# A change to a kernel

A Trainium2 kernel in raw Bass. Each change is traced through the code before it is run; then its result is given, and at the end why.

## The inputs

From the reference program:

~~~python
D_MODEL = 1024
BATCH = 1
SEQ = 512
DEPTH = 2
PLE_DIM = 256
HEAD_DIM = 64
N_Q_HEADS = 16
N_KV_HEADS = 4
Q_PER_KV = N_Q_HEADS // N_KV_HEADS
WINDOW = 128
BLOCK = 128
ROPE_THETA = 10000.0
ATT_Q = N_Q_HEADS * HEAD_DIM
ATT_KV = N_KV_HEADS * HEAD_DIM
RW_HEADS = 16
RW_HEAD = 64
RW_DIM = RW_HEADS * RW_HEAD
DECAY_RANK = 64
ICLR_RANK = 64
GATE_RANK = 160
RW_SHIFT_COLS = 3 * RW_DIM + DECAY_RANK + ICLR_RANK + GATE_RANK
D_IN = ATT_Q + 2 * ATT_KV + RW_SHIFT_COLS + 2 * D_MODEL
FFN_DIM = 2816
CONV_W = 3
NORM_EPS = 1e-6
GN_EPS = 64e-5
POOL_WINDOWS = (2, 4, 8, 16)
N_POOL_GROUPS = len(POOL_WINDOWS)
POOL_GROUP_DIM = D_MODEL // 8
POOL_DIM = N_POOL_GROUPS * POOL_GROUP_DIM
N_HEADS = D_MODEL // 128
QK_NOPE = 64
QK_ROPE = 32
V_DIM = 64
Q_LORA = 384
KV_LORA = 256
ATTN_DIM = N_HEADS * V_DIM
Q_BLOCK = 128
D_FF = 4 * D_MODEL
N_MOD = 6
EPS = 1e-6
IN_SPLITS = (POOL_DIM, Q_LORA, KV_LORA, QK_ROPE, D_MODEL, D_MODEL)
D_IN_2 = sum(IN_SPLITS)
def setup_inputs(seed=0):
    out = dict(first_inputs(seed))
    for name, value in second_inputs(seed + 1).items():
        if name != "x":
            out[name + "_2"] = value
    return out
def setup_inputs(seed=0):
    import zlib
    import numpy as np
    out = dict(_drawn_inputs(seed))
    spreads = {}
    factors = {'att_sinks': 4.512,
     'rw_gn_b': 5.179,
     'conv_b': 4.865,
     'ln1_g_2': 8.0,
     'ln2_g_2': 8.0,
     'b_ada_2': 6.409,
     'q_norm_g_2': 8.0,
     'w_uq_2': 5.505,
     'kv_norm_g_2': 8.0,
     'w_uk_2': 6.332,
     'pool_scale_2': 8.0,
     'final_g_2': 2.828}
    for name, (base, spread) in spreads.items():
        noise = np.random.default_rng([zlib.crc32(name.encode()), seed]).standard_normal(out[name].shape)
        drawn = base * np.exp(spread * noise) if base else spread * noise
        out[name] = __import__('jax').numpy.asarray(drawn.astype(out[name].dtype))
    for name, factor in factors.items():
        out[name] = (out[name] * factor).astype(out[name].dtype)
    return out
~~~

## The kernel

This version passes the check below. Parts that the changes do not touch are left out, as marked.

~~~python
from contextlib import ExitStack
import numpy as np
import concourse.bass as bass
from concourse import mybir
F32 = mybir.dt.float32
F32R = mybir.dt.float32r
I32 = mybir.dt.int32
BF16 = mybir.dt.bfloat16
ACT = mybir.ActivationFunctionType
ALU = mybir.AluOpType
AX = mybir.AxisListType
ADD, SUB, MUL, MAX = ALU.add, ALU.subtract, ALU.mult, ALU.max
P = 128
TOK = 512
BLK = 4
D = 1024
KD = D // P
LAYERS = 2
UNIT = 1024
RAW = 2
SLOTS = 3
# ... lines 22 to 25 left out
ADA, ADA_LAG, SUM_LAG = 2, 3, 4
ADA_W, ADA_K = 512, 2
# ... lines 28 to 44 left out
QT, KVT = 3, 2
FT2 = 4 * D // P
MODS = 48
# ... lines 48 to 71 left out
        self.at = {n: i + 1 for i, n in enumerate(names)}
# ... lines 73 to 79 left out
    return dict(zip(names, made)), sorted(m.num for m in made)
# ... lines 81 to 88 left out
def norm_square_act(act, s, b, name, i, src):
    if i >= 2:
        act.wait_ge(s[name + "_ss"], i - 1)
    act.activation(b["sq"][:, i % 2], src, ACT.Square).then_inc(s[name + "_sq"], 1)
def table_act(act, b, name, func):
    at = WARM.index(name)
    act.activation(b["warm"][:, at:at + 1], b["c"]("eps6"), func)
def norm_root_act(act, s, b, name, n, dim):
    rt = b["rtn" if name == "nx" else "rt"]
    act.wait_ge(s[name + "_ss"], n)
    act.activation(rt[:], b["ps"][:, b["norm_bank"], 0:BLK], ACT.Sqrt, scale=1.0 / dim, bias=b["c"]("eps6")) \
        .then_inc(s[name + "_rt"], 1)
def norm_act(act, s, b, name, src, n, dim, ready=None):
    for i in range(n):
        if ready:
            act.wait_ge(*ready(i))
        norm_square_act(act, s, b, name, i, src(i))
    norm_root_act(act, s, b, name, n, dim)
# ... lines 107 to 122 left out
def norm_sum_pe(pe, s, b, name, i, n):
    pe.wait_ge(s[name + "_sq"], i + 1)
    column_sums(pe, b, b["sq"][:, i % 2], i == 0, i == n - 1).then_inc(s[name + "_ss"], 1)
# ... lines 126 to 130 left out
        last = column_sums(pe, b, b["sq"][:, i % 2], False, i == KD - 1)
    last.then_inc(s[name + "_ss"], 1)
def norm_spread_pe(pe, s, b, name):
    if name != "n1":
        pe.wait_ge(s[name + "_rs"], 1)
    rt = b["rtn" if name == "n1" else "rt"]
    for c in range(BLK):
        last = pe.transpose(b["rstd"][:, c * P:(c + 1) * P], rt[:, c:c + 1].broadcast_to([P, P]), b["c"]("ident"))
    last.then_inc(s[name + "_sp"], 1)
def norm_pe(pe, s, b, name, n):
    for i in range(n):
        norm_sum_pe(pe, s, b, name, i, n)
    norm_spread_pe(pe, s, b, name)
def norm_dve(dve, s, name, b):
    dve.wait_ge(s[name + "_rt"], 1)
    dve.reciprocal(b["rt"][:], b["rt"][:]).then_inc(s[name + "_rs"], 1)
    dve.wait_ge(s[name + "_sp"], 1)
# ... lines 148 to 150 left out
def split_matmuls(pe, ps, left, right, n, start=True, stop=True):
    last = None
    for k in range(n):
        for i, (a, c) in enumerate(((0, 0), (0, 1), (1, 0))):
            last = pe.matmul(ps, left[a](k), right[c](k), start=start and k == 0 and i == 0,
                             stop=stop and k == n - 1 and i == 2)
    return last
def tiles_of(high, low):
    return (lambda k: high[:, k]), (lambda k: low[:, k])
def columns_of(unit, n, at=0, width=P, j=0, m=P):
    def part(x):
        w = x[:, at:at + n * width].rearrange("p (k n) -> p k n", k=n)
        return lambda k: w[:, k, j:j + m]
    return part(unit[0]), part(unit[1])
# ... lines 165 to 168 left out
class Ring:
    def __init__(self, s, b):
        self.s, self.b, self.u = s, b, 0
    def take(self, pe):
        slot = weight_slot(self.b, self.u)
# ... lines 174 to 177 left out
class HighParts:
    def __init__(self, s, b, freed):
        self.s, self.b, self.freed, self.u = s, b, freed, LEAD
    def upto(self, act, n):
        while self.u < min(n, len(self.freed) + self.b["leads"]):
            u = self.u
            act.wait_ge(self.s[f"w_in{u % RAW}"], 16 * (u // RAW))
            if u >= SLOTS:
                act.wait_ge(*self.freed[u - SLOTS])
            act.activation(self.b["Whi"][:, weight_slot(self.b, u)], self.b["raw"][:, raw_slot(self.b, u)], ACT.Copy).then_inc(self.s["w_hi"], 1)
            self.u += 1
    def around(self, act, u):
        self.upto(act, u + SLOTS)
def low_parts(pool, s, b, first, end, pieces=1):
    for u in range(max(first, LEAD), end):
        pool.wait_ge(s["w_hi"], u - LEAD + 1)
        slot = weight_slot(b, u)
# ... lines 195 to 198 left out
def stream_loads(sp, s, b, first, end, beside=None):
    for u in range(first, end):
        if u >= RAW + LEAD:
            sp.wait_ge(s["w_lo"], u - RAW - LEAD + 1)
        units, total = b["units"], b["units"].shape[0]
# ... lines 204 to 212 left out
def mods_dve(dve, s, b, m):
    g, kp = m // ADA_N, m % ADA_N
    sums, made = b["ps"][:, MOD_BANK], b["macc"][:, g % 2]
    w = b["ada"][:, m % ADA].rearrange("p (k n) -> p k n", k=ADA_K)
    dve.wait_ge(s[f"ada_in{m % ADA}"], 16 * (m // ADA + 1))
    if kp == ADA_N - 1 and g >= 2:
        dve.wait_ge(s["m_p"], 4 * (g - 1))
    for i in range(ADA_K):
        col = b["cact"][:, ADA_K * kp + i:ADA_K * kp + i + 1]
        if kp == 0 and i == 0:
            if m:
                dve.wait_ge(s["md_v"], ADA_K * m)
            dve.tensor_scalar(sums, w[:, i], col, None, MUL).then_inc(s["md_v"], 1)
        else:
            dve.wait_ge(s["md_v"], ADA_K * m + i)
            last = kp == ADA_N - 1 and i == ADA_K - 1
            dve.scalar_tensor_tensor(out=made if last else sums, in0=w[:, i], scalar=col, in1=sums, op0=MUL, op1=ADD) \
                .then_inc(s["md_v"], 1)
# ... lines 231 to 238 left out
def split_act(act, s, name, b, high, n, shift=None, extra=None):
    for i in range(n):
        if extra:
            extra(i)
        act.wait_ge(s[name + "_t"], i + 1)
        if shift:
            act.activation(high[:, i], b["t2"][:, i % 2], ACT.Identity, bias=shift(i)).then_inc(s[name + "_hi"], 1)
        else:
            act.activation(high[:, i], b["t2"][:, i % 2], ACT.Copy).then_inc(s[name + "_hi"], 1)
def split_dve(dve, s, name, b, make, high, low, n, shift=None):
    def tile(i):
        if i >= 2:
            dve.wait_ge(s[name + "_lo"], i - 1)
        make(i, b["t2"][:, i % 2]).then_inc(s[name + "_t"], 1)
    tile(0)
    for i in range(n):
        if i + 1 < n:
            tile(i + 1)
        dve.wait_ge(s[name + "_t"], i + 1)
        dve.wait_ge(s[name + "_hi"], i + 1)
        if shift:
            dve.scalar_tensor_tensor(out=low[:, i], in0=b["t2"][:, i % 2], scalar=shift(i), in1=high[:, i].bitcast(F32),
                                     op0=ADD, op1=SUB).then_inc(s[name + "_lo"], 1)
        else:
            dve.tensor_tensor(low[:, i], b["t2"][:, i % 2], high[:, i].bitcast(F32), SUB) \
                .then_inc(s[name + "_lo"], 1)
def scaled(dve, b, src, gain):
    return lambda i, dst: dve.scalar_tensor_tensor(out=dst, in0=src[:, i], scalar=gain(i), in1=b["rstd"][:], op0=MUL, op1=MUL)
# ... lines 267 to 273 left out
def angle_steps(dve, s, b, name, freq, names):
    tab = b["tab_" + name]
    ang, pos, turn, red = tab[:, 0], tab[:, 1].bitcast(I32), tab[:, 2], tab[:, 3]
    step = s[name + "_step"]
    for x in names:
        at = ANGLE(0, x)
# ... lines 280 to 294 left out
        elif x[0] in "bc":
# ... lines 296 to 307 left out
PREP_V = Steps("c0", "c1", "c2", "c3", "kkr", "cx", "big", "rn", "kk", "b", "na", "nr", "kf", "ks", "rk",
# ... lines 309 to 327 left out
POST_V = Steps("d", "rr", "rw", "yn", "ya", "o", "og", "yh", "yl")
# ... lines 329 to 340 left out
def shared_order():
# ... lines 342 to 363 left out
    banks, before, last = {}, {}, {}
# ... lines 365 to 367 left out
        elif key in START_BANK:
# ... lines 369 to 375 left out
        banks[key], before[key] = bank, last.get(bank)
        last[bank] = key
# ... lines 378 to 415 left out
    high, low = columns_of(ring.held, KD)
    at = n * part
    last = split_matmuls(pe, rwkv_bank(b, "g", p, x), (lambda k: high(at + k), lambda k: low(at + k)),
                         tiles_of(b["hh"][:, at:at + n], b["hl"][:, at:at + n]), n, start=part == 0, stop=part == parts - 1)
# ... lines 420 to 426 left out
    high, low = columns_of(ring.held, KD)
    at = n * part
    last = split_matmuls(pe, rwkv_bank(b, "q", i), (lambda k: high(at + k), lambda k: low(at + k)),
                         tiles_of(b["hh"][:, at:at + n], b["hl"][:, at:at + n]), n, start=part == 0, stop=part == parts - 1)
# ... lines 431 to 435 left out
def rwkv_lora_pe(pe, s, b, ring, p):
# ... lines 437 to 439 left out
    banks = [claim(pe, s, b, "g", p, y) for y in "wa"]
# ... lines 441 to 446 left out
    ps = claim(pe, s, b, "g", p, "g")
    if p:
        pe.wait_ge(s["front_a"], FRONT_A(p - 1, "trV"))
    split_matmuls(pe, ps, columns_of(w, 2, at=2 * P), tiles_of(b["loh"][:, 1:3], b["lol"][:, 1:3]), 2).then_inc(s["gemm_p"], 1)
# ... lines 451 to 458 left out
        last = pe.transpose(ps[:, c * P:(c + 1) * P], wide[:, c * P:(c + 1) * P], b["c"]("ident"))
# ... lines 460 to 465 left out
    ps = claim(pe, s, b, "ssq", p)
# ... lines 467 to 469 left out
    ps = claim(pe, s, b, "rn", p)
    pe.wait_ge(s["prep_v"], PREP_V(p, "rn"))
    head_spread(pe, ps, b["sqk"], b).then_inc(s["ssq_p"], 1)
def rwkv_turn_pe(pe, s, b, p, x):
    q = p % 2
    src, step = {"trA": (b["ar"][:, q, :, 0], "na"), "trB": (b["bh"], "bh"), "trK": (b["kh"], "kh"), "trV": (b["v"][:, q], "v")}[x]
# ... lines 476 to 493 left out
    ps = b["ps"][:, TR_BANK[x]]
    for c in range(BLK):
        blk = src[:, c] if x == "trA" else src[:, c * P:(c + 1) * P]
        last = pe.transpose(ps[:, c * P:(c + 1) * P], blk, b["c"]("ident"))
# ... lines 498 to 645 left out
    ps = claim(pe, s, b, "post", p, x)
    if x == "mean":
        pe.wait_ge(s["tail_v"], TAIL_V(p, "Y"))
        last = pe.matmul(ps, b["c"]("bd"), b["y"][:], start=True, stop=True)
    elif x == "var":
        pe.wait_ge(s["post_a"], POST_A(p, "sq"))
        last = head_sums(pe, ps, b["ysq"], b)
    else:
        pe.wait_ge(s["post_v"], POST_V(p, "rw"))
        last = head_spread(pe, ps, b["ysq"], b)
# ... lines 656 to 665 left out
        elif x in "wa":
# ... lines 667 to 699 left out
    ps = b["ps"][:, TR_BANK[x]]
# ... lines 701 to 769 left out
def rwkv_mix_dve(dve, s, b, p, names="rkv"):
    dst = {"r": b["r"][:], "k": b["k"][:], "v": b["v"][:, p % 2]}
    for x in names:
        j = "rkv".index(x)
        step = b["dz"][:, 2 if p == 0 and x == "r" else j]
# ... lines 775 to 795 left out
def rwkv_prep1_dve(dve, s, b, p):
    done = lambda x: dve.wait_ge(s["prep_v"], PREP_V(p, x))
# ... lines 798 to 802 left out
def rwkv_rn_dve(dve, s, b, p):
    done = lambda x: dve.wait_ge(s["prep_v"], PREP_V(p, x))
# ... lines 805 to 808 left out
def rwkv_prep2_dve(dve, s, b, p):
    done = lambda x: dve.wait_ge(s["prep_v"], PREP_V(p, x))
# ... lines 811 to 835 left out
def rwkv_prep3_dve(dve, s, b, p):
    done = lambda x: dve.wait_ge(s["prep_v"], PREP_V(p, x))
# ... lines 838 to 933 left out
def rwkv_out_dve(dve, s, b, p, names):
    done = lambda x: dve.wait_ge(s["post_v"], POST_V(p, x))
    ps = rwkv_bank(b, "post", p, "rr")
# ... lines 937 to 962 left out
def rwkv_pe(pe, s, b, ring):
    pair = [ring.take(pe) for _ in range(2)]
# ... lines 965 to 979 left out
    for p in range(PAIRS):
# ... lines 981 to 986 left out
        def amid(l):
# ... lines 988 to 1086 left out
def rwkv_dve(dve, s, b):
    def mixed(i):
        dve.wait_ge(s["lo_z"], i + 1)
        dve.tensor_tensor(b["dz"][:, i], b["zp"][:, i, 0:TOK], b["zp"][:, i, 1:TOK + 1], SUB).then_inc(s["lo_d"], 1)
# ... lines 1091 to 1093 left out
    def low(i):
        dve.wait_ge(s["lo_hi"], i + 1)
        dve.tensor_tensor(b["lol"][:, i], b["lo"][:, i], b["loh"][:, i].bitcast(F32), SUB).then_inc(s["lo_lo"], 1)
# ... lines 1097 to 1199 left out
def attention_pe(pe, s, b, ring):
    h = tiles_of(b["hh"], b["hl"])
# ... lines 1202 to 1206 left out
    for i in range(QEARLY, 10):
# ... lines 1208 to 1212 left out
        split_matmuls(pe, b["ps"][:, i % 4], columns_of(w, KD), h, KD).then_inc(s["qkv_p"], 1)
# ... lines 1214 to 1275 left out
def attention_act(act, s, b, high):
    for i in range(QEARLY, 10):
# ... lines 1278 to 1284 left out
        act.activation(b["zr"][:, i % 2], b["ps"][:, i % 4], ACT.Identity, scale=HD ** -0.5 if i < 8 else 1.0).then_inc(s["q_z"], 1)
# ... lines 1286 to 1288 left out
    for t in range(BLK):
        act.wait_ge(s["qkv_p"], 15 + t)
        act.activation(b["vtok"][:, t], b["ps"][:, t, 0:256], ACT.Copy).then_inc(s["v_z"], 1)
# ... lines 1292 to 1303 left out
    def out_high(m):
        act.wait_ge(s["pv_p"], 2 * m + 2)
        act.activation(b["aoh"][:, m], b["ps"][:, 6 + m % 2], ACT.Copy).then_inc(s["ao_hi"], 1)
    exps(0, 0)
    exps(0, 1)
    for m in range(PAIRS):
        for nn in range(2):
# ... lines 1311 to 1318 left out
            if nn:
                act.activation(b["PT"][:, 2], ps, ACT.Copy).then_inc(s["pt_a"], 1)
            else:
                act.activation(b["PT"][:, 0, 1:4:2], ps[:, 1:4:2], ACT.Copy).then_inc(s["pt_a"], 1)
    out_high(PAIRS - 1)
def attention_dve(dve, s, b):
# ... lines 1325 to 1346 left out
    def denominators(m):
# ... lines 1348 to 1350 left out
        dve.reciprocal(b["rd"][:, m], b["rd"][:, m]).then_inc(s["normp_v"], 1)
    def out_low(m):
        dve.wait_ge(s["ao_hi"], m + 1)
        dve.tensor_tensor(b["aol"][:, m], b["ps"][:, 6 + m % 2], b["aoh"][:, m].bitcast(F32), SUB).then_inc(s["ao_lo"], 1)
# ... lines 1355 to 1389 left out
def gated_pe(pe, s, b, ring, sources):
    for t in range(4):
        for i, (src, ready) in enumerate(sources):
            if t == 0 and ready:
                pe.wait_ge(*ready)
            for j in range(2):
# ... lines 1396 to 1399 left out
                split_matmuls(pe, b["ps"][:, 2 * i + j], columns_of(w, KD), src, KD).then_inc(s["gate_p"], 1)
def mixed_high_act(act, s, b, first, end):
    act.wait_ge(s["gate_p"], 8 * 3 + 4)
    for i in range(first, end):
        act.wait_ge(s["gate_v"], MIX_V(i // 2, f"m{i % 2}"))
        act.activation(b["hh"][:, i], b["mixed"][:, i], ACT.Copy).then_inc(s["mx_hi"], 1)
def mixed_low_dve(dve, s, b, first, end):
    for i in range(first, end):
        dve.wait_ge(s["mx_hi"], i + 1)
        dve.tensor_tensor(b["hl"][:, i], b["mixed"][:, i], b["hh"][:, i].bitcast(F32), SUB).then_inc(s["mx_lo"], 1)
def gated_act(act, s, b, high, unit, units, extra=None, amid=None):
    for t in range(4):
        if extra:
            extra(t)
        for i in range(4):
            if amid:
                amid(t, i)
# ... lines 1417 to 1423 left out
        for i in range(4, units):
            high.around(act, unit(t, i))
    mixed_high_act(act, s, b, KD - 2, KD)
def gated_dve(dve, s, b, out, extra=None):
    for t in range(4):
# ... lines 1429 to 1433 left out
            dve.wait_ge(s["gate_p"], 8 * t + 5 + i)
            dve.wait_ge(s["gate_a"], 4 * t + i + 1)
            dve.tensor_tensor(b["sg"][:, i], b["sg"][:, i], b["ps"][:, 4 + i], MUL).then_inc(s["gate_v"], 1)
        dve.wait_ge(s["gate_v"], MIX_V(t, "b1"))
# ... lines 1438 to 1445 stand in the diff
def split_pair(pe, ready, banks, units, b, done):
    for k in range(KD):
        pe.wait_ge(ready, k + 1)
        for ps, w in zip(banks, units):
            last = split_matmuls(pe, ps, columns_of(w, 1, at=k * P), tiles_of(b["hh"][:, k:k + 1], b["hl"][:, k:k + 1]), 1,
# ... lines 1451 to 1456 stand in the diff
            pair = [ring.take(pe) for _ in range(2)]
            split_pair(pe, ready, [b["ps"][:, i] for i in range(2)], pair, b, done)
        elif m >= 2:
            w = ring.take(pe)
# ... lines 1461 to 1464 left out
            split_product(pe, b["ps"][:, m % 4], w, b).then_inc(done, 1)
    summed_squares_pe(pe, s, b, name)
def copy_act(act, b, mm, copied, dst, high, first, after, n=8, func=ACT.Copy):
    for m in range(n):
        high.around(act, first + m)
# ... lines 1470 to 1476 stand in the diff
        dve.scalar_tensor_tensor(out=b["t2"][:, i % 2], in0=y[:, i], scalar=gain(i), in1=b["rstd"][:], op0=MUL, op1=MUL) \
# ... lines 1478 to 1483 stand in the diff
UP_A = Steps("ca", "cb")
UP_V = Steps("a1", "a2", "b1", "b2")
def ffn_order(tiles, part_units):
    order, at = [], []
# ... lines 1488 to 1502 left out
    return order, dict(zip(order, at)), u
# ... lines 1504 to 1508 left out
def down_pe(pe, s, b, ring, part, m, tiles):
# ... lines 1510 to 1512 left out
    if m == 0:
        pe.wait_ge(s["g_lo"], g + n)
    i = KD * part + m
    if tiles == FT and i < PAIRED:
        if i >= 2:
            pe.wait_ge(s["dn_v"], i - 1)
    elif i >= 3:
        pe.wait_ge(s["dn_v"], i - 2)
    right = [lambda k, x=x: x[:, (g + k) % GRING] for x in (b["gh"], b["gl"])]
    split_matmuls(pe, b["ps"][:, down_bank(i, tiles)], columns_of(w, n), right, n).then_inc(s["dn_p"], 1)
# ... lines 1523 to 1525 left out
def ffn_pe(pe, s, b, ring):
    for at, key in enumerate(FFN1[0]):
        if 0 <= at - SUM_LAG < MODS and (at - SUM_LAG) % ADA_N == ADA_N - 1:
            mods_pe(pe, s, b, (at - SUM_LAG) // ADA_N)
        if key[0] == "up":
            i, j = key[1:]
# ... lines 1532 to 1543 stand in the diff
            down_pe(pe, s, b, ring, key[1], key[2], FT)
            if key[2] == KD - 1:
                summed_squares_pe(pe, s, b, "n4")
        elif key[2] == 0:
            pe.wait_ge(s["mods_v"], 1)
            last_down_pe(pe, s, b, ring, FT)
def last_down_pe(pe, s, b, ring, tiles):
# ... lines 1551 to 1554 left out
    for first, end in ((0, early), (early, n)):
        pe.wait_ge(s["g_lo"], g + end)
        right = [lambda k, x=x: x[:, (g + first + k) % GRING] for x in (b["gh"], b["gl"])]
        for m in range(OPEN):
            i = KD * (parts - 1) + m
            if first == 0:
                held.append(ring.take(pe))
                pe.wait_ge(s["dn_v"], i - 2)
            left = [lambda k, x=x: x(first + k) for x in columns_of(held[m], n)]
            last = split_matmuls(pe, b["ps"][:, down_bank(i, tiles)], left, right, end - first, start=first == 0, stop=end == n)
            if end == n:
                last.then_inc(s["dn_p"], 1)
def ffn_act(act, s, b, high, first):
    def gelu(i):
        act.wait_ge(s["up_v"], UP_V(i, "a2"))
        act.activation(b["ps"][:, 2 * (i % 2)], b["acc"][:, 2 * (i % 2)], ACT.Gelu_apprx_tanh).then_inc(s["up_ge"], 1)
    def g_high(i):
        act.wait_ge(s["up_g"], i + 1)
        if i >= GRING:
            act.wait_ge(s["dn_p"], KD * ((i - GRING) // PART + 1))
        act.activation(b["gh"][:, i % GRING], b["ps"][:, 2 * (i % 2)], ACT.Copy).then_inc(s["g_hi"], 1)
    for key in FFN1[0]:
        high.around(act, first + FFN1[1][key])
        if key[0] == "up":
            i, j = key[1:]
# ... lines 1580 to 1592 stand in the diff
                g_high(i)
        elif key[1] == PARTS1 - 1:
            for m in (key[2] - 1,) if key[2] < KD - 1 else range(key[2] - 1, KD):
                if m >= 0:
                    act.wait_ge(s["dn_v"], KD * (PARTS1 - 1) + m + 1)
                    summed_square_act(act, s, b, "n4", m, b["yT"][:, m])
def down_dve(dve, s, b, part, m):
    i = KD * part + m
    dve.wait_ge(s["dn_p"], i + 1)
    ps = b["ps"][:, down_bank(i, FT)]
    if part == 0:
        dve.tensor_copy(b["yT"][:, m], ps).then_inc(s["dn_v"], 1)
    else:
        dve.tensor_tensor(b["yT"][:, m], b["yT"][:, m], ps, ADD).then_inc(s["dn_v"], 1)
def ffn_dve(dve, s, b):
    def product(i):
        dve.wait_ge(s["up_ge"], i + 1)
        dve.wait_ge(s["up_v"], UP_V(i, "b2"))
        bank = b["ps"][:, 2 * (i % 2)]
        dve.tensor_tensor(bank, bank, b["acc"][:, 2 * (i % 2) + 1], MUL).then_inc(s["up_g"], 1)
    def g_low(i):
        dve.wait_ge(s["g_hi"], i + 1)
        dve.tensor_tensor(b["gl"][:, i % GRING], b["ps"][:, 2 * (i % 2)], b["gh"][:, i % GRING].bitcast(F32), SUB).then_inc(s["g_lo"], 1)
    for at, key in enumerate(FFN1[0]):
        if at == MODS + SUM_LAG + 1:
            dve.wait_ge(s["m_p"], MODS)
            dve.tensor_copy(b["mods"][:, b["layer"]], b["ps"][:, b["norm_bank"], 0:MODS]).then_inc(s["mods_v"], 1)
        if key[0] == "down":
            down_dve(dve, s, b, key[1], key[2])
            if key[1] == PARTS1 - 1:
                square_sum_dve(dve, s, b, "n4", key[2] - 2)
            if at < MODS:
                mods_dve(dve, s, b, at)
# ... lines 1626 to 1645 stand in the diff
    out = [(s["lo_mm"], i + 1) for i in range(3)]
    for p in range(PAIRS):
        out += [(s["gemm_p"], GEMM(p, x)) for x in ("rkgv" if p else "krgv")]
    out += [(s["qkv_p"], i + 1) for i in range(10)] + [(s["qkv_p"], 14), (s["qkv_p"], 18)]
    out += [(s["gate_p"], i + 1) for i in range(32)]
    out += [(s["wo_p"], i + 1) for i in range(KD)]
    for key in FFN1[0]:
        out.append((s["up_p"], 2 * key[1] + key[2] + 1) if key[0] == "up" else (s["dn_p"], KD * key[1] + key[2] + 1))
    out += [(s["e_p"], 4), (s["e_p"], 8)] + [(s["pg_p"], i + 1) for i in range(KD)]
# ... lines 1655 to 1657 left out
AT_WO = AT_GATE + 32
AT_FFN = AT_WO + KD
AT_E = AT_FFN + FFN1[2]
AT_PG = AT_E + 2
UNITS1 = AT_PG + KD
def enter_layer(b, layer, units, next_units):
    b["layer"], b["units"], b["next_units"] = layer, units, next_units
    b["leads"] = LEAD if next_units is not None else 0
def leave_layer(b):
    total = b["units"].shape[0]
    b["slot0"], b["raw0"] = (b["slot0"] + total) % SLOTS, (b["raw0"] + total) % RAW
def first_block(nc, b, stream, stream_after, ple, ada, positions):
    names = ["tb2" + x for x in TABLE_SEMS] + ["tab_out", "n1_sp"] + \
# ... lines 1671 to 1677 stand in the diff
        def sb(into, name, *shape, dt=F32):
            b[name] = into.enter_context(nc.sbuf_tensor(name, [P, *shape], dt))
        sb(ctx, "hh", KD, TOK, dt=F32R)
        sb(ctx, "hl", KD, TOK, dt=F32R)
        b["p"] = lambda name, i: b["par"][:, b["layer"], PAR1[name] + i:PAR1[name] + i + 1]
        with ExitStack() as c:
            rwkv_buffers(c, nc, b)
        with ExitStack() as c:
            for name, *shape in (("t1", 2, TOK), ("t2", 2, TOK), ("sq", 2, TOK), ("sacc", TOK)):
                sb(c, name, *shape)
            with ExitStack() as c2:
                for name in ("aoh", "aol"):
                    sb(c2, name, KD, TOK, dt=F32R)
                with ExitStack() as c3:
                    for name, *shape in (("qk", 10, TOK), ("vtok", BLK, 256), ("zr", 2, TOK), ("sm", 3, 8, 256),
                                         ("PT", BLK, 4, P), ("top", PAIRS, 8, 3), ("parts", PAIRS, 8, 2), ("rd", PAIRS, 8)):
                        sb(c3, name, *shape)
# ... lines 1695 to 1700 left out
                    sb(c3, "sg", 4, TOK)
                    sb(c3, "tab_tb2", 4, TOK)
            with ExitStack() as c2:
                sb(c2, "yT", KD, TOK)
# ... lines 1705 to 1711 stand in the diff
                    sb(c3, "ph", 2, TOK, dt=F32R)
                    sb(c3, "pl", 2, TOK, dt=F32R)
                    sb(c3, "eT", KD, TOK)
        freed = freed_units1(s)
        assert len(freed) == UNITS1
        ffn_done = (s["dn_p"], KD * PARTS1)
        for layer in range(LAYERS):
            enter_layer(b, layer, stream[layer], stream[layer + 1] if layer + 1 < LAYERS else stream_after[0])
            with nc.Block() as block:
                @block.sync
                def _(sp):
                    sp.dma_start(b["park_x"], b["xT"][:]).then_inc(s["x_out"], 16)
# ... lines 1724 to 1726 left out
                    sp.dma_start(b["xT"][:], b["park_x"]).then_inc(s["x_back"], 16)
# ... lines 1728 to 1750 left out
                def _(pool):
# ... lines 1752 to 1761 left out
                    pool.wait_ge(s["p_hi"], 1)
                    pool.tensor_tensor(b["pl"][:], b["pT"][:], b["ph"][:].bitcast(F32), SUB).then_inc(s["p_lo"], 1)
                    low_parts(pool, s, b, AT_PG, AT_PG + 1)
                    for i in range(KD):
# ... lines 1766 to 1768 left out
                        pool.tensor_tensor(b["hl"][:, i], b["xT"][:, i], b["hh"][:, i].bitcast(F32), SUB).then_inc(s["h3_lo"], 1)
                    low_parts(pool, s, b, AT_PG + 2, UNITS1 + b["leads"])
                @block.tensor
                def _(pe):
                    ring = Ring(s, b)
                    h = tiles_of(b["hh"], b["hl"])
                    norm_spread_pe(pe, s, b, "n1")
                    rwkv_pe(pe, s, b, ring)
                    pe.wait_ge(s["post_a"], POST_A(PAIRS - 1, "sd"))
                    attention_pe(pe, s, b, ring)
                    gated_pe(pe, s, b, ring, ((h, None), (h, None), (tiles_of(b["aoh"], b["aol"]), (s["ao_lo"], PAIRS)),
                                              (tiles_of(b["yrh"], b["yrl"]), (s["y_back"], 32 * PAIRS))))
# ... lines 1781 to 1787 stand in the diff
                        if m % 4 == 0:
                            w = ring.take(pe)
                        if m == 0:
                            pe.wait_ge(s["p_lo"], 1)
                        if m >= 4:
                            pe.wait_ge(s["e_z"], m - 3)
                        split_matmuls(pe, b["ps"][:, m % 4], columns_of(w, 2, width=512, j=m % 4 * P), tiles_of(b["ph"], b["pl"]), 2) \
                            .then_inc(s["e_p"], 1)
                    pe.wait_ge(s["e_z"], 6)
                    project_pe(pe, s, b, ring, s["pg_p"], s["pg_z"], s["h3_lo"], "n5", (s["e_z"], KD))
                    norm_spread_pe(pe, s, b, "n5")
                    for i in range(KD):
                        norm_sum_pe(pe, s, b, "nx", i, KD)
                @block.scalar
                def _(act):
                    high = HighParts(s, b, freed)
                    high.upto(act, 2)
                    split_act(act, s, "h1", b, b["hh"], KD, extra=lambda i: high.upto(act, 3 if i == 5 else 2))
# ... lines 1806 to 1815 left out
                            act.wait_ge(s["tb2_sin"], 2)
                            act.dma_start(b["park_tab"][:, 1], b["tab_tb2"][:, 3]).then_inc(s["tab_out"], 16)
                    gated_act(act, s, b, high, lambda t, i: AT_GATE + 8 * t + i, 8, sines)
                    table_act(act, b, "n2", ACT.Sqrt)
                    def square_y(m):
# ... lines 1821 to 1829 stand in the diff
                    act.activation(b["ph"][:], b["pT"][:], ACT.Copy).then_inc(s["p_hi"], 1)
                    for m in range(KD):
                        high.around(act, AT_E + m // 4)
                        act.wait_ge(s["e_p"], m + 1)
                        act.activation(b["eT"][:, m], b["ps"][:, m % 4], ACT.Copy).then_inc(s["e_z"], 1)
                        act.wait_ge(s["res2"], 2 * m + 2)
                        act.activation(b["hh"][:, m], b["xT"][:, m], ACT.Copy).then_inc(s["h3_hi"], 1)
                    for m in range(KD):
# ... lines 1838 to 1845 left out
                        summed_square_act(act, s, b, "n5", m, b["yT"][:, m])
                    norm_root_act(act, s, b, "n5", 1, D)
                    norm_act(act, s, b, "nx", lambda i: b["xT"][:, i], KD, D, lambda i: (s["res3"], 2 * i + 2))
                @block.vector
                def _(dve):
                    dve.wait_ge(s["n1_sp"], 1)
                    split_dve(dve, s, "h1", b, scaled(dve, b, b["xT"], lambda i: b["p"]("mix_pre", i)), b["hh"], b["hl"], KD)
                    dve.wait_ge(s["zeroed"], 1)
                    rwkv_dve(dve, s, b)
                    attention_dve(dve, s, b)
                    gated_dve(dve, s, b, b["mixed"],
                              lambda t: angle_steps(dve, s, b, "tb2", "freq2", list(ANGLE.at)[(0, 5, 9, 15)[t]:(5, 9, 15, 15)[t]]))
                    for i in range(1, KD - 2):
# ... lines 1859 to 1867 stand in the diff
                    residual_dve(dve, s, b, s["res2"], b["yT"], lambda i: b["p"]("ffn_post", i))
                    for m in range(KD):
                        dve.wait_ge(s["pg_z"], m + 1)
                        dve.wait_ge(s["e_z"], m + 1)
                        dve.tensor_tensor(b["yT"][:, m], b["t1"][:, m % 2], b["eT"][:, m], MUL).then_inc(s["pg_v"], 1)
                        square_sum_dve(dve, s, b, "n5", m - 1)
                    norm_dve(dve, s, "n5", b)
                    residual_dve(dve, s, b, s["res3"], b["yT"], lambda i: b["p"]("ple", i))
# ... lines 1876 to 1881 left out
HEAD_SEMS = ["bada_v", "g1s", "z_p", "z_z", "kr_p", "kr_v", "q_p", "uq_z",
             "perm_p", "rope_v", "uv_p", "uv_z", "kr_g", "score_p", "soft_v", "soft_a", "tr_p", "pt_a", "pv_p",
             "pn_v", "ao_hi", "ao_lo", "pool_s", "pool_m", "pool_d", "pool_hi", "pool_lo", "pm_p", "pm_hi", "pm_lo",
             "gate_p", "gate_a", "gate_v", "wo_p", "res1", "g2s",
             "f1_p", "f1_a", "f1_v", "g_hi", "g_lo", "dn_p", "dn_v", "mx_hi", "mx_lo", "w_in0", "w_in1", "w_hi", "w_lo",
             *[n + x for n in ("h1", "cq", "ck", "h2") for x in SPLIT_SEMS]]
# ... lines 1888 to 1901 left out
def wide_gemm(pe, s, b, i, w, n, width, j):
    right = tiles_of(b["cqh"], b["cql"]) if n == QT else tiles_of(b["ckh"], b["ckl"])
    split_matmuls(pe, b["ps"][:, Q_BANK[i]], columns_of(w, n, width=width, j=j * P), right, n).then_inc(s["q_p"], 1)
def second_pe(pe, s, b):
    ring = Ring(s, b)
    norm_spread_pe(pe, s, b, "n1")
    pair = [ring.take(pe) for _ in range(2)]
    split_pair(pe, s["h1_lo"], [b["ps"][:, i] for i in range(2)], pair, b, s["z_p"])
    def z_tile(i):
# ... lines 1911 to 1913 left out
        split_product(pe, b["ps"][:, i % 4], w, b).then_inc(s["z_p"], 1)
# ... lines 1915 to 1959 left out
    for t in range(BLK):
        pe.wait_ge(*((s["uq_z"], copied(8 + t)) if t < 2 else (s["uv_z"], t - 1)))
        left = [lambda k, x=x: x[:, k, t * P:(t + 1) * P] for x in (b["ckh"], b["ckl"])]
        split_matmuls(pe, b["ps"][:, 4 + t % 2], left, tiles_of(*right), KVT).then_inc(s["uv_p"], 1)
# ... lines 1964 to 1992 left out
    for key in FFN2[0]:
        if key[0] == "up":
            i = key[1]
            if i == 0:
                pair = [ring.take(pe) for _ in range(2)]
# ... lines 1998 to 2003 left out
            split_product(pe, b["ps"][:, i % 4], w, b).then_inc(s["f1_p"], 1)
# ... lines 2005 to 2011 left out
def gated2_pe(pe, s, b, ring):
    for t in range(4):
        for i in range(4):
# ... lines 2015 to 2020 left out
                    split_matmuls(pe, b["ps"][:, 4 + g], columns_of(w, 1, at=g * P), tiles_of(b["poolh"][:, g:g + 1], b["pooll"][:, g:g + 1]), 1) \
# ... lines 2022 to 2025 left out
            split_product(pe, b["ps"][:, i], w, b).then_inc(s["gate_p"], 1)
        for i, src in enumerate((tiles_of(b["yph"], b["ypl"]), tiles_of(b["aoh"], b["aol"]))):
# ... lines 2028 to 2030 left out
            for j in range(2):
                if t:
                    pe.wait_ge(s["gate_v"], MIX_V(t - 1, "ab"[i] + str(j)))
                split_matmuls(pe, b["ps"][:, 4 + 2 * i + j], columns_of(w, 4, width=256, j=j * P), src, 4).then_inc(s["gate_p"], 1)
def second_act(act, s, b, freed):
    high = HighParts(s, b, freed)
    high.upto(act, 2)
    split_act(act, s, "h1", b, b["hh"], KD, lambda i: b["mod"][:, i:i + 1], extra=lambda i: high.upto(act, 3 if i == 5 else 2))
    def z_copy(i):
        high.around(act, i)
        act.wait_ge(s["z_p"], i + 1)
        if i == 5:
            act.activation(b["kr"][64:96], b["ps"][64:96, i % 4], ACT.Copy).then_inc(s["z_z"], 1)
        else:
            dst = b["cq"][:, i] if i < 3 else b["ckv"][:, i - 3] if i < 5 else b["u"][:, i - 6, 16:16 + TOK]
            act.activation(dst, b["ps"][:, i % 4], ACT.Copy).then_inc(s["z_z"], 1)
# ... lines 2047 to 2066 left out
    for i in range(10):
        high.around(act, Q_UNIT[i])
        act.wait_ge(s["q_p"], i + 1)
        ps = b["ps"][:, Q_BANK[i]]
        if i < 2:
            act.activation(b["zr2"][:, i], ps, ACT.Copy).then_inc(s["uq_z"], 1)
        else:
            dst, h = (b["qh"], 2 * (i - 2)) if i < 6 else (b["kh2"], 2 * (i - 6))
            for u in range(2):
                act.activation(dst[0:NOPE, h + u], ps[half(u)], ACT.Copy).then_inc(s["uq_z"], 1)
    high.around(act, AT2_UV)
    table_act(act, b, "exp", ACT.Exp)
    for t in range(BLK):
        act.wait_ge(s["uv_p"], t + 1)
        act.activation(b["vtok2"][:, t], b["ps"][:, 4 + t % 2], ACT.Copy).then_inc(s["uv_z"], 1)
# ... lines 2082 to 2089 left out
    def out_high(j):
        act.wait_ge(s["pv_p"], 2 * j + 2)
        act.activation(b["aoh"][:, j], b["ps"][:, 6 + j % 2], ACT.Copy).then_inc(s["ao_hi"], 1)
    exps(0)
    for h in range(H2):
# ... lines 2095 to 2098 left out
        for n in range(BLK):
# ... lines 2100 to 2102 left out
            act.activation(b["PT2"][:, KOFF[n]:KOFF[n] + n + 1].rearrange("k x q -> k (x q)"), b["ps"][:, 4 + n % 2, 0:(n + 1) * P],
                           ACT.Copy).then_inc(s["pt_a"], 1)
    out_high(H2 // 2 - 1)
    for g in range(4):
        act.wait_ge(s["pool_d"], g + 1)
        act.activation(b["poolh"][:, g], b["u"][:, g, 16:16 + TOK], ACT.Copy).then_inc(s["pool_hi"], 1)
    def pooled(t, i):
        if t == 0 and i == 3:
            for g in range(4):
                act.wait_ge(s["pm_p"], g + 1)
                act.activation(b["yph"][:, g], b["ps"][:, 4 + g], ACT.Copy, scale=b["p2"]("ps", g)).then_inc(s["pm_hi"], 1)
    gated_act(act, s, b, high, gate2_unit, 6, amid=pooled)
    table_act(act, b, "n2", ACT.Sqrt)
    for m in range(KD):
        if m + 1 < KD:
            high.around(act, AT2_WO + m + 1)
        act.wait_ge(s["res1"], m + 1)
# ... lines 2120 to 2122 left out
    def g_high(i):
        act.wait_ge(s["f1_v"], i + 1)
        if i >= GRING:
            act.wait_ge(s["dn_p"], KD * ((i - GRING) // PART + 1))
        act.activation(b["gh"][:, i % GRING], b["gt"][:, i % 4], ACT.Copy).then_inc(s["g_hi"], 1)
    for key in FFN2[0]:
        high.around(act, AT2_FFN + FFN2[1][key])
        if key[0] == "up":
            i = key[1]
            act.wait_ge(s["f1_p"], i + 1)
            if i >= 4:
                act.wait_ge(s["g_lo"], i - 3)
# ... lines 2135 to 2140 left out
        elif key[1] == PARTS2 - 1:
            for m in (key[2] - 1,) if key[2] < KD - 1 else range(key[2] - 1, KD):
                if m >= 0:
                    act.wait_ge(s["dn_v"], KD * (PARTS2 - 1) + m + 1)
                    summed_square_act(act, s, b, "nx", m, b["xT"][:, m])
    norm_root_act(act, s, b, "nx", 1, D)
def second_dve(dve, s, b):
    dve.tensor_tensor(b["mod"][:], b["mods"][:, b["layer"]], b["p2s"]("bada", 0, MODS), ADD).then_inc(s["bada_v"], 1)
# ... lines 2149 to 2194 left out
    def out_low(j):
        dve.wait_ge(s["ao_hi"], j + 1)
        dve.tensor_tensor(b["aol"][:, j], b["ps"][:, 6 + j % 2], b["aoh"][:, j].bitcast(F32), SUB).then_inc(s["ao_lo"], 1)
    soft(0)
    soft(1)
    for h in range(H2):
        q = h % 2
        dve.wait_ge(s["soft_a"], 4 * h + 4)
        dve.reciprocal(b["sum2"][:, q], b["sum2"][:, q]).then_inc(s["pn_v"], 1)
# ... lines 2204 to 2212 left out
    for g in range(4):
        dve.wait_ge(s["pool_hi"], g + 1)
        dve.tensor_tensor(b["pooll"][:, g], b["u"][:, g, 16:16 + TOK], b["poolh"][:, g].bitcast(F32), SUB).then_inc(s["pool_lo"], 1)
    for g in range(4):
        dve.wait_ge(s["pm_hi"], g + 1)
        dve.scalar_tensor_tensor(out=b["ypl"][:, g], in0=b["ps"][:, 4 + g], scalar=b["p2"]("ps", g), in1=b["yph"][:, g].bitcast(F32),
                                 op0=MUL, op1=SUB).then_inc(s["pm_lo"], 1)
    gated_dve(dve, s, b, b["mixed"])
    for m in range(KD):
        dve.wait_ge(s["wo_p"], m + 1)
        dve.scalar_tensor_tensor(out=b["xT"][:, m], in0=b["ps"][:, m % 4], scalar=b["mod"][:, 16 + m:17 + m], in1=b["xT"][:, m],
                                 op0=MUL, op1=ADD).then_inc(s["res1"], 1)
# ... lines 2225 to 2231 left out
    def g_low(i):
        dve.wait_ge(s["g_hi"], i + 1)
        dve.tensor_tensor(b["gl"][:, i % GRING], b["gt"][:, i % 4], b["gh"][:, i % GRING].bitcast(F32), SUB).then_inc(s["g_lo"], 1)
    for key in FFN2[0]:
# ... lines 2236 to 2243 left out
        else:
            i, m = KD * key[1] + key[2], key[2]
            dve.wait_ge(s["dn_p"], i + 1)
            if i >= KD:
                dve.wait_ge(s["dn_v"], i - KD + 1)
            dve.scalar_tensor_tensor(out=b["xT"][:, m], in0=b["ps"][:, 4 + i % 3], scalar=b["mod"][:, 40 + m:41 + m], in1=b["xT"][:, m],
                                     op0=MUL, op1=ADD).then_inc(s["dn_v"], 1)
# ... lines 2251 to 2300 left out
        sb(ctx, "hh", KD, TOK, dt=F32R)
        sb(ctx, "hl", KD, TOK, dt=F32R)
# ... lines 2303 to 2391 left out
def layout1(a):
# ... lines 2393 to 2402 left out
    last = np.zeros((L, P, KD, P), np.float32)
    last[..., :32] = ktiles(w, slice(lo0 + 256, lo0 + 288))
    units = [tile(w, lo0), tile(w, lo0 + P), unit_of(last)]
# ... lines 2406 to 2444 left out
def layout2(a):
    L = LAYERS
    ada, w = a["w_ada_2"], a["w_in_2"]
    def tile(m, c, k=slice(None)):
        return unit_of(ktiles(m, slice(c, c + P))[:, :, k])
    last = np.zeros((L, P, KD, P), np.float32)
    last[..., NOPE:QK] = ktiles(w, slice(1152, 1184))
    units = [tile(w, 512 + P * i) for i in range(QT + KVT)] + [unit_of(last)] + [tile(w, P * i) for i in range(4)]
# ... lines 2453 to 2574 left out
def shared_buffers(ctx, nc):
# ... lines 2576 to 2581 left out
    b["xT"] = ctx.enter_context(nc.sbuf_tensor("xT", [P, KD, TOK], F32))
# ... lines 2583 to 2592 left out
    b["ps"] = ctx.enter_context(nc.psum_tensor("ps", [P, 8, TOK], F32))
# ... lines 2594 to 2618 left out
~~~

## The check

Each version is built for the chip and then run in the instruction-level simulator with its race detector on. The run must end, and the outputs must be finite and agree with the reference within bounds. A version can fail by a data race, a semaphore race, a deadlock, NaN or inf, wrong values, a read of memory that it has not written, or a refusal by the build. The simulator fills memory that was never written with NaN and refuses most reads of bytes that still belong to an earlier tile. The race detector takes semaphore waits and drains, with what follows from them, as order. Queue order serves between TensorE's matmuls and transposes, except in the row-tile case below; on another engine it does not order a compute instruction's write after an earlier compute instruction's read, whatever the distance. It also counts as data races, when nothing orders them, two engines on one PSUM bank and 32-partition quadrant, reads included; two matmuls from different row tiles of one tiling mode into one bank and quadrant; and two Pool instructions in which different Q7 cores both read or both write the same 16 partitions, the cores being counted from each operand's start partition. A wait on an engine's compute instruction covers its earlier compute instructions. Most reads of SBUF or PSUM bytes last written under another tensor's name are refused, padding included.

## Change 1, to the kernel above

~~~diff
--- before.py
+++ after.py
@@ -1438,8 +1438,10 @@
         for j in range(2):
             dve.tensor_tensor(out[:, 2 * t + j], b["sg"][:, j], b["sg"][:, 2 + j], ADD).then_inc(s["gate_v"], 1)
     mixed_low_dve(dve, s, b, KD - 2, KD)
-def split_product(pe, ps, w, b):
+def split_product(pe, ps, w, b, amid=None):
     for k in range(KD):
+        if amid and k == amid[0]:
+            amid[1]()
         last = split_matmuls(pe, ps, columns_of(w, 1, at=k * P), tiles_of(b["hh"][:, k:k + 1], b["hl"][:, k:k + 1]), 1,
                              start=k == 0, stop=k == KD - 1)
     return last
@@ -1451,6 +1453,15 @@
                                  start=k == 0, stop=k == KD - 1)
             if k == KD - 1:
                 last.then_inc(done, 1)
+def summed_pair(pe, s, b, name, banks, units, done):
+    for k in range(KD):
+        pe.wait_ge(s["h2_lo"], k + 1)
+        for ps, w in zip(banks, units):
+            last = split_matmuls(pe, ps, columns_of(w, 1, at=k * P), tiles_of(b["hh"][:, k:k + 1], b["hl"][:, k:k + 1]), 1,
+                                 start=k == 0, stop=k == KD - 1)
+            if k == KD - 1:
+                last.then_inc(done, 1)
+        norm_sum_pe(pe, s, b, name, k, KD)
 def project_pe(pe, s, b, ring, done, copied, ready, name, later=None):
     for m in range(KD):
         if m == 0:
@@ -1470,7 +1481,11 @@
         act.wait_ge(mm, m + 1)
         act.activation(dst[:, m], b["ps"][:, m % 4], func).then_inc(copied, 1)
         after(m)
-def residual_dve(dve, s, b, step, y, gain):
+def raw_low(dve, s, b, i, gain):
+    dve.wait_ge(s["h2_hi"], i + 1)
+    dve.scalar_tensor_tensor(out=b["hl"][:, i], in0=b["xT"][:, i], scalar=gain, in1=b["hh"][:, i].bitcast(F32), op0=MUL, op1=SUB) \
+        .then_inc(s["h2_lo"], 1)
+def residual_dve(dve, s, b, step, y, gain, behind=None):
     for i in range(KD):
         if i >= 2:
             dve.wait_ge(step, 2 * (i - 1))
@@ -1478,6 +1493,10 @@
             .then_inc(step, 1)
         dve.wait_ge(step, 2 * i + 1)
         dve.tensor_tensor(b["xT"][:, i], b["xT"][:, i], b["t2"][:, i % 2], ADD).then_inc(step, 1)
+        if behind:
+            for k in (i - 1,) if i < KD - 1 else (i - 1, i):
+                if k >= 0:
+                    behind(k)
 def scale_dve(dve, s, b, done, src, dst, gain, n=KD):
     for i in range(n):
         scaled(dve, b, src, gain)(i, dst[:, i]).then_inc(done, 1)
@@ -1532,12 +1551,13 @@
             if i == 0:
                 if j == 0:
                     pair = [ring.take(pe) for _ in range(2)]
-                    split_pair(pe, s["h2_lo"], [b["ps"][:, x] for x in range(2)], pair, b, s["up_p"])
+                    summed_pair(pe, s, b, "n3", [b["ps"][:, x] for x in range(2)], pair, s["up_p"])
                 continue
             w = ring.take(pe)
             if i >= 2:
                 pe.wait_ge(*((s["up_v"], UP_V(i - 2, "b2")) if j else (s["g_lo"], i - 1)))
-            split_product(pe, b["ps"][:, 2 * (i % 2) + j], w, b).then_inc(s["up_p"], 1)
+            split_product(pe, b["ps"][:, 2 * (i % 2) + j], w, b, amid=(1, lambda: norm_spread_pe(pe, s, b, "n3")) if i == 1 and j == 0 else None) \
+                .then_inc(s["up_p"], 1)
         elif key[1] < PARTS1 - 1:
             down_pe(pe, s, b, ring, key[1], key[2], FT)
         elif key[2] >= OPEN:
@@ -1580,13 +1600,13 @@
             slot = 2 * (i % 2) + j
             if j == 1:
                 gelu(i)
-            act.wait_ge(s["up_p"], 2 * i + j + 1)
+            elif i:
+                g_high(i - 1)
+            act.wait_ge(s["up_n"], 2 * i + j + 1)
             if i >= 2 and j == 1:
                 act.wait_ge(s["up_g"], i - 1)
             act.activation(b["acc"][:, slot], b["ps"][:, slot], ACT.Identity, scale=b["p"]("cw2", j * FT + i),
                            bias=b["p"]("cb", j * FT + i)).then_inc(s["up_a"], 1)
-            if j == 0 and i:
-                g_high(i - 1)
             if j == 1 and i == FT - 1:
                 high.upto(act, first + FFN1[1][("down", PARTS1 - 1, OPEN - 1)] + 1)
                 table_act(act, b, "n4", ACT.Sqrt)
@@ -1626,20 +1646,24 @@
             continue
         i, j = key[1:]
         slot = 2 * (i % 2) + j
+        if i == 0 and j == 0:
+            dve.wait_ge(s["r3_a"], 1)
+        dve.wait_ge(s["up_p"], 2 * i + j + 1)
+        dve.tensor_tensor(b["ps"][:, slot], b["ps"][:, slot], b["r3"][:], MUL).then_inc(s["up_n"], 1)
+        if j == 0 and i:
+            g_low(i - 1)
+        if at < MODS:
+            mods_dve(dve, s, b, at)
         dve.wait_ge(s["up_a"], UP_A(i, ("ca", "cb")[j]))
         dve.scalar_tensor_tensor(out=b["acc"][:, slot, 1:TOK], in0=b["ps"][:, slot, 0:TOK - 1], scalar=b["p"]("cw1", j * FT + i),
                                  in1=b["acc"][:, slot, 1:TOK], op0=MUL, op1=ADD).then_inc(s["up_v"], 1)
         dve.wait_ge(s["up_v"], UP_V(i, "ab"[j] + "1"))
         dve.scalar_tensor_tensor(out=b["acc"][:, slot, 2:TOK], in0=b["ps"][:, slot, 0:TOK - 2], scalar=b["p"]("cw0", j * FT + i),
                                  in1=b["acc"][:, slot, 2:TOK], op0=MUL, op1=ADD).then_inc(s["up_v"], 1)
-        if j == 0 and i:
-            g_low(i - 1)
         if j == 1:
             product(i)
             if i == FT - 1:
                 g_low(i)
-        if at < MODS:
-            mods_dve(dve, s, b, at)
 def norms(*names):
     return [n + x for n in names for x in NORM_SEMS]
 def freed_units1(s):
@@ -1671,7 +1695,7 @@
         [f"ada_in{i}" for i in range(ADA)] + ["md_v", "m_p", "mods_v"] + [f"w_in{i}" for i in range(RAW)] + ["w_hi", "w_lo", "ple_in", "zeroed", "x_out", "x_back"] + \
         norms("n2", "n3", "n4", "n5", "nx") + [n + x for n in ("h1", "h2") for x in SPLIT_SEMS] + \
         ["res1", "res2", "res3"] + RWKV_SEMS + ATT_SEMS + ["gate_p", "gate_a", "gate_v", "mx_hi", "mx_lo", "wo_p", "wo_z"] + \
-        ["up_p", "up_a", "up_v", "up_ge", "up_g", "g_hi", "g_lo", "dn_p", "dn_v", "p_hi", "p_lo", "e_p", "e_z",
+        ["up_p", "up_n", "r3_a", "up_a", "up_v", "up_ge", "up_g", "g_hi", "g_lo", "dn_p", "dn_v", "p_hi", "p_lo", "e_p", "e_z",
          "h3_hi", "h3_lo", "pg_p", "pg_z", "pg_v"]
     with ExitStack() as ctx:
         s, every = semaphores(ctx, nc, names)
@@ -1705,7 +1729,7 @@
                 with ExitStack() as c3:
                     for name in ("gh", "gl"):
                         sb(c3, name, GRING, TOK, dt=F32R)
-                    for name, *shape in (("acc", 4, TOK), ("ada", ADA, UNIT), ("macc", 2, ADA_W)):
+                    for name, *shape in (("r3", TOK), ("acc", 4, TOK), ("ada", ADA, UNIT), ("macc", 2, ADA_W)):
                         sb(c3, name, *shape)
                 with ExitStack() as c3:
                     sb(c3, "pT", 2, TOK)
@@ -1781,7 +1805,6 @@
                     pe.wait_ge(s["gate_a"], 16)
                     project_pe(pe, s, b, ring, s["wo_p"], s["wo_z"], s["mx_lo"], "n2")
                     norm_spread_pe(pe, s, b, "n2")
-                    norm_pe(pe, s, b, "n3", KD)
                     ffn_pe(pe, s, b, ring)
                     norm_spread_pe(pe, s, b, "n4")
                     for m in range(KD):
@@ -1821,9 +1844,15 @@
                         act.wait_ge(s["wo_z"], m + 1)
                         summed_square_act(act, s, b, "n2", m, b["yT"][:, m])
                     copy_act(act, b, s["wo_p"], s["wo_z"], b["yT"], high, AT_WO, square_y)
+                    high.upto(act, AT_FFN + SLOTS)
                     norm_root_act(act, s, b, "n2", 1, D)
-                    norm_act(act, s, b, "n3", lambda i: b["xT"][:, i], KD, D, lambda i: (s["res1"], 2 * i + 2))
-                    split_act(act, s, "h2", b, b["hh"], KD)
+                    for i in range(KD):
+                        act.wait_ge(s["res1"], 2 * i + 2)
+                        act.activation(b["hh"][:, i], b["xT"][:, i], ACT.Copy, scale=b["p"]("ffn_pre", i)).then_inc(s["h2_hi"], 1)
+                        norm_square_act(act, s, b, "n3", i, b["xT"][:, i])
+                    norm_root_act(act, s, b, "n3", KD, D)
+                    act.wait_ge(s["n3_sp"], 1)
+                    act.activation(b["r3"][:], b["rstd"][:], ACT.Copy).then_inc(s["r3_a"], 1)
                     ffn_act(act, s, b, high, AT_FFN)
                     norm_root_act(act, s, b, "n4", 1, D)
                     act.wait_ge(s["ple_in"], 16)
@@ -1859,9 +1888,10 @@
                         square_sum_dve(dve, s, b, "n2", i)
                     norm_dve(dve, s, "n2", b)
                     dve.wait_ge(s["x_back"], 16)
-                    residual_dve(dve, s, b, s["res1"], b["yT"], lambda i: b["p"]("mix_post", i))
-                    norm_dve(dve, s, "n3", b)
-                    split_dve(dve, s, "h2", b, scaled(dve, b, b["xT"], lambda i: b["p"]("ffn_pre", i)), b["hh"], b["hl"], KD)
+                    residual_dve(dve, s, b, s["res1"], b["yT"], lambda i: b["p"]("mix_post", i),
+                                 lambda i: raw_low(dve, s, b, i, b["p"]("ffn_pre", i)))
+                    dve.wait_ge(s["n3_rt"], 1)
+                    dve.reciprocal(b["rt"][:], b["rt"][:]).then_inc(s["n3_rs"], 1)
                     dve.wait_ge(s["tab_out"], 32)
                     ffn_dve(dve, s, b)
                     norm_dve(dve, s, "n4", b)
~~~

### Trace

1. Hunks in order.
- `split_product` takes `amid`, a callback before a chosen k.
- `summed_pair` is new: the `split_pair` matmuls (banks 0, 1) plus `norm_sum_pe` after each k (`n3_sq`, `n3_ss`, `norm_bank`).
- `raw_low` is new: `hl[i] = xT[i]*gain - hh[i]`, waiting `h2_hi`, incrementing `h2_lo`. `residual_dve` gains `behind`.
- `ffn_pe` puts the n3 spread inside `up(1,0)` at k = 1.
- `ffn_act` waits `up_n` instead of `up_p`; `g_high(i-1)` moves ahead of that wait.
- `ffn_dve` multiplies the bank by `r3`, increments `up_n`, then runs `g_low(i-1)` and `mods_dve` before waiting `up_a`.
- Semaphores `up_n`, `r3_a`. Buffer `r3` (2 KiB) ahead of `acc`, `ada`, `macc`.
- The main PE, ACT and DVE streams drop `norm_pe`, `split_act`, `norm_dve`, `split_dve` for n3/h2.

2. Arithmetic. Formerly h2 = x·gain·rstd, then the matmul. Now the matmul takes x·gain and each column (token) is multiplied by `r3`, a copy of `rstd` over `[P, TOK]`. The factor depends on the token only, so it commutes with the sum over k. It is applied before `cw2`, `cb` and the shifted reads `0:TOK - 1` and `0:TOK - 2`, so each token carries its own factor. `ACT.Copy` with a pointer scale also stands in `second_act`. Values hold.

3. First loop, can ACT, DVE and PE block each other?
- i = 0: ACT waits `res1` 2, writes `hh[0]` (`h2_hi` 1), squares. DVE does residual 0, then 1, then `raw_low(0)`, which waits `h2_hi` 1. PE k = 0 waits `h2_lo` 1, then `n3_sq` 1, giving `n3_ss` 1.
- i = 4: ACT writes `hh[4]` after `res1` 10; its square waits `n3_ss` 3, so PE k = 2, which needs `raw_low(2)`, issued after residual 3.
- i = 7: DVE calls `behind(6)` and `behind(7)`. `h2_lo` reaches 8, `n3_ss` 8, `up_p` 2.

No cycle.

4. Is `raw_low`'s read of `xT[i]` ordered after the same engine's add? `h2_hi` i+1 comes from ACT after `res1` 2i+2, the add's own increment. Closed. `hl` was last read by the `wo` matmuls; DVE passed `n2_sp`, a later TensorE instruction. `hh` is written by ACT after `act.wait_ge(mm, m + 1)` reached `wo_p` 8.

5. Banks 0 and 1 hold `wo` products copied by ACT. PE's first new write waits `h2_lo` 1, behind `h2_hi` 1, behind all eight ACT copies. Banks 2 and 3 follow in PE order.

6. Which bank is `rstd`? Its number is left out. The `e_p` matmuls fill banks 0 to 3 with no wait on the residual that reads `rstd`, so it is none of those. The former n3 sums wrote `norm_bank` while the residual read `rstd`, so the two differ. Thus the spread inside `up(1,0)` (bank 2) cannot clear bits of the open group; the Trainium skill's PSUM page confines `first_mm` clearing to the bank written.

7. Is the spread's write safe? It waits `n3_rs` 1, which DVE gives after the residual's last read of `rstd`. ACT copies after `n3_sp`. `mods_dve(0)` and the down matmuls could use the bank next. The first is behind `dve.wait_ge(s["r3_a"], 1)`, the second behind `g_lo`, later still on DVE. The first `mods_pe` needs `macc` from DVE, so it too follows ACT's root read of `norm_bank`.

8. Deadlock around `r3_a`: DVE at `up(0,0)` needs PE inside `up(1,0)`, which needs the third FFN weight unit. The pair holds two of three slots. `high.upto(act, AT_FFN + SLOTS)` converts unit AT_FFN+2, waiting only `wo_p` 8. Its raw load waits `w_lo` for AT_FFN only. The spread then needs `n3_rs`, issued by DVE before `ffn_dve`. Neither bank 2 nor that `take` needs DVE's FFN work. The omitted Pool and Sync lines show no wait to count. Closed on the printed lines.

9. FFN loop.
- i = 0, j = 0: DVE takes `up_p` 1, multiplies bank 0, `up_n` 1; ACT reads bank 0 into `acc[0]`; DVE waits `up_a` before its shifted reads.
- i = 0, j = 1: ACT's `gelu(0)` writes bank 0 after `a2`, while DVE multiplies bank 1. Different banks.
- i = 5, j = 0: ACT does `g_high(4)` on bank 0 (after `up_g` 5) while DVE multiplies bank 2; `g_low(4)` waits `g_hi` 5. PE's `up(6,0)` waits `g_lo` 5.
- i = 21, j = 1: `product(21)`, then `g_low(21)`; `g_high(21)` waits `up_g` 22, already coming.

DVE's read of its own product is ordered by `up_n` to ACT and `up_a` back, which covers the stale same-engine read that the Trainium skill warns of on its VectorE page. The multiply has one PSUM and one SBUF input and writes fp32: legal.

10. `g_high(i-1)` before the `up_n` wait: it needs `up_g` i, from DVE's previous key, and for late i a `dn_p` count. DVE increments `up_n` before `g_low`, and `g_high` does not need that multiply. No cycle.

11. `mods_dve` before `up_a`: at m = 11 it waits `m_p` 4, from a PE key earlier than the `up_p` or `dn_p` already seen, if ADA_N is 4 (line omitted). ACT's next step needs only the `up_n` already given, so weight conversion continues and the ada loads are not starved by the move.

12. `acc` reuse: the j = 0 write is behind `up_n` 2i+1, behind PE's `g_lo` i-1; the j = 1 write keeps `up_g` i-1.

13. Overlay of `r3`: ACT writes it before any wait on `tab_out`, while the DMA out of `tab_tb2` may still read. Does `r3` lie there? It takes exactly the former first 2 KiB of `acc`, slot 0. The old ACT wrote that slot after `up_p` 1, which came from `h2_lo`, also ahead of DVE's `tab_out` wait. That version had no race, so those bytes are not the parked table's under any unordered access. The shifted `acc` slots are all written after `up_n`, hence after `tab_out` 32. The shifted `ada` loads' wait stands in omitted lines, as does the total space.

14. Removed waits: DVE's wait on `n3_sp` is replaced by `r3_a`. `h2_t` is no longer incremented, and no printed line waits on it. `t2` is next written far behind ACT's `res1` 16 and `n3_rt`.

15. Forecast: no fault found. The riskiest new access is the `rstd` spread in the middle of `up(1,0)` with the copy to `r3`; it is closed by the wait on `n3_rs`, by `r3_a` ahead of every DVE FFN write, and by step 13 for the bytes. What remains is the unseen ada load ordering, the space and the semaphore total.

Verdict before the run: it passes the check (chance of passing: 83 in 100).

### Result

The version passed the check. It also gave the right result on a Trainium2 chip.

## Why change 1 passed

A near version deadlocked:

~~~text
DeadlockException: Deadlock detected!
simulate(): machine quiescent with 53 timeline(s) still parked — deadlock:
  core 0 I-12331: parked on SemWait { wait: SyncWait { sync_type: semaphore, id: 150, ant_name: Some("n3_sp"), wait_mode: sem_ge_imm, wait_value: Some(1), wait_reg: None }, receive_overhead_ns: 8 }
  core 0 I-1280: parked on SemWait { wait: SyncWait { sync_type: semaphore, id: 133, ant_name: Some("w_hi"), wait_mode: sem_ge_imm, wait_value: Some(88), wait_reg: None }, receive_overhead_ns: 35 }
[cut]
~~~

From that version to this one:

~~~diff
--- before.py
+++ after.py
@@ -1845,4 +1845,5 @@
                         summed_square_act(act, s, b, "n2", m, b["yT"][:, m])
                     copy_act(act, b, s["wo_p"], s["wo_z"], b["yT"], high, AT_WO, square_y)
+                    high.upto(act, AT_FFN + SLOTS)
                     norm_root_act(act, s, b, "n2", 1, D)
                     for i in range(KD):
~~~

The riskiest place is the n3 spread, now issued inside `up(1,0)`. Before reaching it, PE must `take` the third FFN unit, AT_FFN+2. ACT makes that unit's high part, yet ACT also stops at `act.wait_ge(s["n3_sp"], 1)` for the spread.

The last `high.around(act, first + m)` in `copy_act` reaches AT_WO+7+SLOTS, which is AT_FFN+2 as an exclusive bound, so it converts only up to AT_FFN+1. The next call, `high.around` in `ffn_act`, comes after the `n3_sp` wait. The added `high.upto(act, AT_FFN + SLOTS)` converts AT_FFN+2 first. Its slot wait is `wo_p` 8, and its raw load needs low parts only through AT_FFN.

The near version lacks that line. Its message shows one instruction parked on `n3_sp` 1, likely ACT's wait, and one on `w_hi` 88, likely Pool's `low_parts` waiting for AT_FFN+2. AT_FFN counts to 87, so 89-LEAD+1 is 88 if LEAD is 2, a value not printed. PE would then wait for the unit and ACT for PE: a cycle.

The deciding rule comes from the code: a conversion needed before a signal must precede the wait for that signal. In the kernel before the change ACT had no `n3_sp` wait; `norm_pe` ran before any FFN `take`.

The trace in hindsight. The forecast was right. Step 8 decided it: two of three slots are held by the pair, and the early `high.upto` supplies the third unit. The near run's deadlock supports that reading.

Step 8 has one false phrase, "waiting only `wo_p` 8": `upto` also waits on `w_in{u % RAW}` for the raw load. The conclusion stands, since that load needs `w_lo` only through AT_FFN.

The pass settles for the simulator what steps 11 and 13 left open: the ada loads, ADA_N and the space. Those steps, and the bank of `rstd` in step 6, rested on left-out lines or inference. The correct chip result agrees with the arithmetic of step 2.

To carry over. When a signal moves behind the take of another streamed unit, count the exclusive bound of the last conversion before the wait for that signal, and check that every unit taken before the signal is already converted.
